# A change to a kernel

A Trainium2 kernel in Tile. Each change is traced through the code before it is run; then its result is given, and at the end why.

## The inputs

From the reference program:

~~~python
D_MODEL = 1024
BATCH = 1
SEQ = 512
DEPTH = 1
CHUNK = 64
LEFT_CHUNKS = 8
BAND = (LEFT_CHUNKS + 1) * CHUNK
N_HEADS = 8
HEAD_DIM = 64
ATTN_W = N_HEADS * HEAD_DIM
CONV_W = D_MODEL // 2
CONV_K = 3
MAX_REL_PAST = 256
NUM_REL = (CHUNK - 1) + MAX_REL_PAST + 1
PLE_DIM = 256
N_GROUPS = 4
EXPERTS_PER_GROUP = 8
N_EXPERTS = N_GROUPS * EXPERTS_PER_GROUP
TOP_K = 2
D_EXPERT = 512
BLK = 128
EPS = 1e-6
IN_WIDTHS = [ATTN_W, ATTN_W, ATTN_W, CONV_W, CONV_W, CONV_W, D_MODEL, D_MODEL]
IN_TOTAL = sum(IN_WIDTHS)
SPLITS = [int(v) for v in np.cumsum(IN_WIDTHS)[:-1]]
DEPTH_2 = 2
N_META = 16
N_A_LAYERS = DEPTH_2 // 2
N_B_LAYERS = DEPTH_2 - N_A_LAYERS
POOL_WINDOWS = (2, 4, 8, 16)
N_POOL_GROUPS = len(POOL_WINDOWS)
POOL_GROUP_DIM = D_MODEL // N_POOL_GROUPS
N_Q_HEADS = D_MODEL // HEAD_DIM
N_KV_HEADS = max(1, N_Q_HEADS // 8)
GROUP = N_Q_HEADS // N_KV_HEADS
ATTN_DIM = N_Q_HEADS * HEAD_DIM
KV_DIM = N_KV_HEADS * HEAD_DIM
WINDOW = 128
BLOCK = 128
N_BUCKETS = 32
def setup_inputs(seed=0):
    out = dict(first_inputs(seed))
    for name, value in second_inputs(seed + 1).items():
        if name != "x":
            out[name + "_2"] = value
    return out
def setup_inputs(seed=0):
    import zlib
    import numpy as np
    out = dict(_drawn_inputs(seed))
    spreads = {}
    factors = {'g_q': 6.283,
     'g_k': 4.637,
     'b_group': 41.143,
     'b_router': 3.684,
     'g_ple': 30.944,
     'b_ple_gate': 32.838,
     'b_k_2': 51.991,
     'b_q_2': 5.808,
     'sinks_2': 8.0}
    for name, (base, spread) in spreads.items():
        noise = np.random.default_rng([zlib.crc32(name.encode()), seed]).standard_normal(out[name].shape)
        drawn = base * np.exp(spread * noise) if base else spread * noise
        out[name] = __import__('jax').numpy.asarray(drawn.astype(out[name].dtype))
    for name, factor in factors.items():
        out[name] = (out[name] * factor).astype(out[name].dtype)
    return out
~~~

## The kernel

This version passes the check below. Parts that the changes do not touch are left out, as marked.

~~~python
import math
from collections import deque
from contextlib import ExitStack
import numpy as np
import concourse.bass as bass
import concourse.tile as tile
from concourse import mybir
from concourse.masks import make_identity
F32 = mybir.dt.float32
F32R = mybir.dt.float32r
F16 = mybir.dt.float16
BF16 = mybir.dt.bfloat16
I32 = mybir.dt.int32
AF = mybir.ActivationFunctionType
OP = mybir.AluOpType
AX = mybir.AxisListType
P = 128
D = 1024
S = 512
NT = S // P
KC = D // P
EPS = 1e-6
NEG = -1e30
N_META = 16
L2 = S + N_META
HALF = L2 // 2
D_FF = 2816
FC = D_FF // P
N_E = 32
U = 2048
SL = 64
WIDE = {"wide": 6, "wide2": 2}
TURN = 2
# ... lines 34 to 39 stand in the diff
def bcast(ap, n):
    return bass.AP(tensor=ap.tensor, offset=ap.offset, ap=[[0, n]] + [list(x) for x in ap.ap])
class Rows:
    def __init__(self, net, ats):
        self.net, self.nc, self.ats = net, net.nc, ats
    def choose(self, j):
        n = len(self.ats)
        if j == 0:
            self.one = self.net.picks.tile([P, NT, 2, SL], F32, tag="one", name="one", bufs=2)[:, :, :n]
        self.nc.vector.tensor_tensor(self.one[:, :, j], self.net.slot[:, None, :].to_broadcast([P, NT, SL]),
                                     self.ats[j][:, :, None].to_broadcast([P, NT, SL]), OP.is_equal)
    def gather(self, k0):
        n = len(self.ats)
        if k0 % 4 == 0:
            self.ps = self.net.tmp()[:, :4 * n * SL].rearrange("p (k a) -> p k a", k=4)
        for k in range(k0, k0 + 2):
            for t in range(NT):
                self.nc.tensor.matmul(self.ps[:, k % 4], self.net.n2[t][:, k * P:(k + 1) * P],
                                      self.one[:, t].rearrange("p j s -> p (j s)"), start=t == 0, stop=t == NT - 1)
    def split(self, k0):
        n = len(self.ats)
        if k0 == 0:
            self.x = self.net.pw.tile([P, 2, KC, 2 * SL], F32R, tag="xT", name="xT", bufs=2)[:, :n]
        x = self.x[:, :, k0:k0 + 4].rearrange("p j k a -> p k j a")
        self.net.split(x[:, :, :, :SL], x[:, :, :, SL:], self.ps.rearrange("p k (j s) -> p k j s", j=n))
class Block:
    def __init__(self, net, pool, rows, j, si, y2):
        self.net, self.nc, self.pool = net, net.nc, pool
        self.rows, self.j, self.si, self.y2 = rows, j, si, y2
        self.ps, self.sb, self.py = [None, None], [None, None], None
    def mm(self, i, k0, w, n=4):
        if k0 == 0:
            self.ps[i] = self.net.acc()
        for r in range(n):
            for k, x in enumerate(w(r)):
                kc = k0 + r
                self.nc.tensor.matmul(self.ps[i], self.rows.x[:, self.j, kc], x, start=kc + k == 0, stop=kc == KC - 1 and k == 1)
    def evac(self, i):
        sb = self.sb[i] = self.pool.tile([P, 4, P], F32, tag="gu", name="gu")
        self.nc.scalar.copy(sb.rearrange("q fc p -> q p fc"), self.ps[i].rearrange("q (p fc) -> q p fc", fc=4))
    def fold(self, i):
        if i == 0:
            self.pt = self.net.tmp()
        for fc in range(4):
            c0 = 256 * i + SL * fc
            self.nc.tensor.matmul(self.pt[:, c0:c0 + SL], self.sb[i][:, fc], self.net.sel, start=True, stop=True)
    def silu(self):
        self.hd = self.pool.tile([P, 256], F32, tag="hd", name="hd")
        self.nc.scalar.activation(self.hd, self.pt[:, 0:256], AF.Silu)
    def mult(self):
        self.nc.vector.tensor_tensor(self.hd, self.pt[:, 256:512], self.hd, OP.mult)
# ... lines 91 to 98 stand in the diff
                for k, x in enumerate(w(fc - f0, slice(512 * hf, 512 * hf + 512))):
                    self.nc.tensor.matmul(self.py[hf], self.hT[:, fc], x, start=fc + k == 0, stop=fc == 3 and k == 1)
    def add(self):
        self.ys = self.pool.tile([SL, D], F32, tag="ys", name="ys")
        for hf in range(2):
            y = self.ys[:, 512 * hf:512 * hf + 512]
            self.nc.scalar.copy(y, self.py[hf][SL:, :])
            self.nc.vector.tensor_tensor(y, self.py[hf][:SL, :], y, OP.add)
    def scatter(self):
        return self.nc.gpsimd.indirect_dma_start(
            out=self.y2, out_offset=bass.IndirectOffsetOnAxis(ap=self.si(), axis=0), in_=self.ys, in_offset=None,
            bounds_check=2 * S - 1, oob_is_err=False)
class Net:
    def __init__(self, ctx, tc, a):
        self.ctx, self.tc, self.nc, self.a = ctx, tc, tc.nc, a
        nc = self.nc
        pool = lambda name, bufs, **k: ctx.enter_context(tc.tile_pool(name=name, bufs=bufs, **k))
        self.const = pool("const", 1)
        self.small = pool("small", 4)
        self.ps = pool("ps", 1, space=bass.MemoryType.PSUM)
        self.dram = pool("scratch", 1, space=bass.MemoryType.DRAM)
        self.wp = pool("wp", 1)
        self.keep = pool("keep", 1, reuse_waits="tile")
        self.front = ExitStack()
        self.wide = self.front.enter_context(tc.tile_pool(name="wide", bufs=1, reuse_waits="tile"))
        self.n_ = 0
        self.wr, self.wn, self.raw_wide, self.cut_wide = 0, 0, (0,), (0,)
        c = self.const
        self.ident = c.tile([P, P], F32, name="ident")
        make_identity(nc, self.ident)
        self.mhalf = c.tile([P, 8], F32, name="mhalf")
        nc.gpsimd.memset(self.mhalf, -0.5)
        self.eps = c.tile([P, 8], F32, name="eps")
        nc.gpsimd.memset(self.eps, EPS)
        self.h = self.rows()
    def rows(self):
        x = []
        for _ in range(2):
            self.n_ += 1
            y = self.keep.tile([P, 2 * D], F32, tag="h", bufs=2, name=f"h{self.n_}")
            x += [y[:, :D], y[:, D:]]
        return x
    def acc(self, name="acc"):
        self.n_ += 1
        return self.ps.tile([P, 512], F32, tag="acc", bufs=6, name=f"{name}{self.n_}")
    def tmp(self, name="tmp"):
        self.n_ += 1
        return self.ps.tile([P, 512], F32, tag="tmp", bufs=2, name=f"{name}{self.n_}")
    def load(self, src, shape):
        ra, rb = shape
        assert ra * rb <= U
        self.n_ += 1
        at = self.raw_wide[self.wr % len(self.raw_wide)]
        if at == 1:
            raw = self.slab8()
        elif at == 2:
            raw = self.keep.tile([P, 4 * L2], F32, tag="y", bufs=2, name=f"raw{self.n_}")
        elif at == 3:
            raw = self.keep.tile([P, 2 * D], F32, tag="h", bufs=2, name=f"raw{self.n_}")
        else:
            raw = self.wp.tile([P, U], F32, tag="raw", bufs=2, name=f"raw{self.n_}")
        raw = raw[:, :ra * rb]
        self.wr += 1
        self.nc.sync.dma_start(raw.rearrange("p (a b) -> p a b", a=ra), src)
        step = min(ra, U // 2 // rb)
        return raw, shape, step, [None] * -(-ra // step)
    def slab8(self, tag="wide"):
        self.n_ += 1
        return self.wide.tile([P, U], F32, tag=tag, bufs=WIDE[tag], name=f"{tag}{self.n_}")
    def pair(self, tag="wide"):
        return [self.slab8(tag).bitcast(F32R).rearrange("p (a b) -> p a b", a=4) for _ in range(2)]
    def conv(self, w, i):
        raw, (ra, rb), step, parts = w
        k = min(step, ra - i * step)
        self.n_ += 1
        if self.cut_wide[self.wn % len(self.cut_wide)]:
            x = self.slab8("wide2").bitcast(F32R)
            t = [x[:, :U // 2], x[:, U // 2:]]
        else:
            t = [self.wp.tile([P, U // 2], F32R, tag=tag, bufs=4, name=f"{tag}{self.n_}") for tag in ("whi", "wlo")]
# ... lines 179 to 188 left out
    def parts(self, w):
        return lambda r, cs=slice(None): [x[:, r % w[2], cs] for x in w[3][r // w[2]]]
# ... lines 191 to 202 left out
    def rstd(self, ss, rows, n, eps=True, out=None):
        r = self.small.tile([P, 8], F32, tag="rstd", bufs=8, name="rstd")[:rows, :n] if out is None else out
# ... lines 205 to 213 left out
    def gain(self, pool, src, rows=P, tag="gain", bufs=2):
# ... lines 215 to 218 left out
    def to_feature(self, x, rows, to, col):
        nc = self.nc
        for q in range(2):
            ps = self.tmp()
# ... lines 223 to 227 left out
    def mixer(self):
        nc, tc, a = self.nc, self.tc, self.a
        nT2 = [self.pair() for _ in range(2)]
        nT = lambda kc, cs=slice(None): [x[:, kc % 4, cs] for x in nT2[kc // 4]]
# ... lines 232 to 234 left out
        with tc.tile_pool(name="mx_e", bufs=2, reuse_waits="tile") as pe:
# ... lines 236 to 238 left out
            gm = [self.acc() for _ in range(2)]
            for t in range(NT):
# ... lines 241 to 249 left out
                for hf in range(2):
                    cs = slice(512 * hf, 512 * hf + 512)
# ... lines 252 to 255 left out
        at = ExitStack()
# ... lines 257 to 275 left out
        def tok_group(c0, halves=None, first=None):
            ps = [self.acc() for _ in range(NT)]
            for u in range(2):
# ... lines 279 to 281 left out
                for j0 in range(0, 4, n):
                    for t in range(NT):
                        for j in range(j0, j0 + n):
                            kc = 4 * u + j
                            self.mm3(ps[t], nT(kc, slice(t * P, (t + 1) * P)), w(j), kc == 0, kc == KC - 1)
# ... lines 287 to 290 left out
        def qk(j, dst, ps):
            x4 = pa.tile([P, NT, S], F32, tag="PT", name="x4", bufs=1)
            out = []
            for t in range(NT):
# ... lines 295 to 303 left out
                def turn(t=t, x=x):
                    pst = self.tmp()
# ... lines 306 to 314 left out
        for t, ps in enumerate(tok_group(1024, ks)):
            nc.vector.tensor_tensor(vt[:, t], ps, bb[:, 2], OP.add)
        rel = a["rel1"]
        for h in range(8):
# ... lines 319 to 323 left out
            for t in range(NT):
                n = P * (t + 1)
                pss = self.tmp()
# ... lines 327 to 336 left out
                pst = self.tmp()
# ... lines 338 to 341 left out
            pso = self.tmp()
# ... lines 343 to 346 left out
        def feat_group(c0):
            w = self.weight(w_in[:, :, c0:c0 + 256], (8, 256))
            out = []
            for m in range(2):
                ps = self.acc()
                for kc in range(KC):
                    self.mm3(ps, w(kc, slice(m * P, (m + 1) * P)), nT(kc),
# ... lines 354 to 384 left out
        for g in range(4):
# ... lines 386 to 391 left out
            for nm, c0, bc in (("a", 3072, 24), ("c", 4096, 32)):
                w = self.weight(w_in[:, :, c0 + 256 * g:c0 + 256 * (g + 1)], (8, 256))
                for m in range(2):
                    ps = self.acc()
                    for kc in range(KC):
                        self.mm3(ps, w(kc, slice(m * P, (m + 1) * P)), nT(kc),
# ... lines 398 to 402 left out
            for nm, wsrc, src in (("a", w_pa, ya), ("c", w_pc, yc)):
                w = self.weight(wsrc[:, :, 256 * g:256 * (g + 1)], (4, 256))
                for m in range(2):
                    ps = self.acc()
                    for kc in range(4):
                        self.mm3(ps, w(kc, slice(m * P, (m + 1) * P)), [x[:, kc] for x in src],
# ... lines 409 to 413 left out
    def head(self):
# ... lines 415 to 418 left out
        ps = [self.acc() for _ in range(NT)]
# ... lines 420 to 441 left out
    def out_tile(self, t, k0, k1):
        if k0 == 0:
            self.po = self.acc()
# ... lines 445 to 453 left out
    def logit_rows(self, t):
        nT = self.nT[:, t % 2]
        for q in range(2):
            ps = self.tmp()
# ... lines 458 to 461 left out
    def logits(self, t):
        nT = self.nT[:, t % 2]
        ps = self.acc()
# ... lines 465 to 468 left out
    def logits_out(self, t):
        ps = self.acc()
# ... lines 471 to 486 left out
    def embed(self):
        for u in range(2):
            ps = self.acc().rearrange("p (k b) -> p k b", k=2)
# ... lines 490 to 495 left out
        for hf in range(2):
            for t in range(NT):
                ps = self.acc()
# ... lines 499 to 502 left out
    def warm(self, n):
        ps = self.acc()
# ... lines 505 to 510 left out
        before = pe.tile([P, P], BF16, name="before", bufs=1)
        nc.vector.tensor_scalar(before, iof, 0.0, None, op0=OP.is_gt)
        ones = pe.tile([P, P], BF16, name="ones", bufs=1)
        nc.vector.memset(ones, 1.0)
        slot = self.slot = pr.tile([P, SL], F32, name="slot", bufs=1)
        nc.gpsimd.iota(slot, pattern=[[1, SL]], base=1, channel_multiplier=0, allow_small_or_imprecise_dtypes=True)
# ... lines 517 to 519 left out
        tokv = self.tokv = pr.tile([P, 2, NT], F32, name="tokv", bufs=1)
        nc.gpsimd.iota(tokv, pattern=[[S, 2], [P, NT]], base=1, channel_multiplier=1,
                       allow_small_or_imprecise_dtypes=True)
        self.ones, self.before, self.rank = ones, before, rank
    def route(self):
        nc, pe, pr, lg, rank = self.nc, self.rt, self.pr, self.lg, self.rank
        ones, before, slot, tokv = self.ones, self.before, self.slot, self.tokv
        V, G = nc.vector, nc.gpsimd
        T = lambda shape, name: pe.tile([P] + shape, F32, name=name, bufs=1)
        bc = lambda x, n: x[:, :, None].to_broadcast([P, NT, n])
        gl, el = lg[:, :, 0:4], lg[:, :, 4:36]
        gm, w1_ = T([NT], "gm"), T([NT, 4], "w1_")
        em, g1, first = T([NT, N_E], "em"), T([NT, 4], "g1"), T([3, NT], "first")
        oh = self.oh = [pr.tile([P, NT, N_E], F32, name=f"oh{k}", bufs=1) for k in range(2)]
        top = [T([NT], "top0"), T([NT], "top1")]
        mem = pe.tile([P, NT, N_E], BF16, name="mem", bufs=1)
        def pick(ts):
            n = ts.stop - ts.start
            bc = lambda x, m: x[:, ts, None].to_broadcast([P, n, m])
            rk = lambda m: rank[:, None, :m].to_broadcast([P, n, m])
            def first_of(x, to, best, at, m):
                V.tensor_reduce(best[:, ts], x, AX.X, OP.max)
                yield
                if n == 1:
                    V.scalar_tensor_tensor(to, x, best[:, ts], rk(m), op0=OP.is_equal, op1=OP.mult)
                else:
                    V.tensor_tensor(to, x, bc(best, m), OP.is_equal)
                    yield
                    V.tensor_tensor(to, to, rk(m), OP.mult)
                yield
                V.tensor_reduce(at[:, ts], to, AX.X, OP.max)
                yield
                V.tensor_tensor(to, rk(m), bc(at, m), OP.is_equal)
                yield
            g, e = g1[:, ts], em[:, ts]
            yield from first_of(gl[:, ts], g, gm, first[:, 2], 4)
            V.tensor_scalar(g, g, -1.0, -NEG, op0=OP.add, op1=OP.mult)
            yield
            V.tensor_tensor(e.rearrange("p t (g e) -> p t g e", g=4), el[:, ts].rearrange("p t (g e) -> p t g e", g=4),
                            g[:, :, :, None].to_broadcast([P, n, 4, 8]), OP.add)
            yield
            for k in range(2):
                o = oh[k][:, ts]
                yield from first_of(e, o, top[k], first[:, k], N_E)
                if k == 0:
                    V.scalar_tensor_tensor(e, o, NEG, e, op0=OP.mult, op1=OP.add)
                    yield
            V.tensor_tensor(mem[:, ts], oh[0][:, ts], oh[1][:, ts], OP.add)
        chains = [pick(slice(0, 2)), pick(slice(2, 3)), pick(slice(3, 4))]
        def turns(n, k):
            for _ in range(n):
                for x in chains[:k]:
                    next(x, None)
        turns(3, 1)
        turns(10, 2)
        yield
        turns(20, 3)
        pps = self.tmp()
        pv = pps.rearrange("p (a b) -> p a b", b=N_E)
        for t in range(NT):
            for u in range(t + 1):
                nc.tensor.matmul(pv[:, t], before if u == t else ones, mem[:, u], start=u == 0, stop=u == t)
        for u in range(NT):
            nc.tensor.matmul(pv[:, NT], ones, mem[:, u], start=u == 0, stop=u == NT - 1)
        at = self.at = pr.tile([P, NT, N_E], F32, name="at", bufs=1)
        V.scalar_tensor_tensor(at, pv[:, 0:NT], 1.0, mem, op0=OP.add, op1=OP.mult)
        cnt = pe.tile([P, N_E], F32, name="cnt", bufs=1)
        V.tensor_copy(cnt, pv[:, NT])
        self.cnt = cnt
        yield
        vv = pe.tile([P, 2, NT, N_E], F16, name="vv", bufs=1)
        pos = []
        for k in range(2):
            t1 = pe.tile([P, NT, N_E], F32, tag="t1", name="t1")
            G.tensor_tensor(t1, at, oh[k], OP.mult)
            pos.append(T([NT], f"pos{k}"))
            V.tensor_reduce(pos[k], t1, AX.X, OP.add)
            G.tensor_tensor(vv[:, k], oh[k], bc(tokv[:, k], N_E), OP.mult)
        sm = [x.rearrange("p t e -> p (t e)").bitcast(F16).rearrange("p (t s) -> p t s", t=NT) for x in (em, t1)]
        for k in range(2):
            for t in range(NT):
                G.tensor_scalar(sm[k][:, t], slot, pos[k][:, t:t + 1], None, op0=OP.is_equal)
        yield
        ips = self.tmp()
        for k in range(2):
            for t in range(NT):
                nc.tensor.matmul(ips[:SL, :N_E], sm[k][:, t], vv[:, k, t], start=k + t == 0,
                                 stop=k == 1 and t == NT - 1)
        self.si = pr.tile([SL, N_E], I32, name="si", bufs=1)
        self.indices(pe, ips[:SL, :N_E], self.si, N_E)
        yield
        V.tensor_tensor(w1_, gl, bc(gm, 4), OP.subtract)
        nc.scalar.activation(w1_, w1_, AF.Exp)
        den = T([NT], "den")
        V.tensor_reduce(den, w1_, AX.X, OP.add)
        e2, w = T([NT], "e2"), self.w
        V.tensor_tensor(e2, top[1], top[0], OP.subtract)
        nc.scalar.activation(e2, e2, AF.Exp)
        dd = T([NT], "dd")
        V.scalar_tensor_tensor(dd, e2, 1.0, den, op0=OP.add, op1=OP.mult)
        V.reciprocal(w[0], dd)
        V.tensor_tensor(w[1], w[0], e2, OP.mult)
        yield
        ex = self.ex = pr.tile([P, N_E], F32, name="ex", bufs=1)
        ex2 = T([N_E], "ex2")
        G.tensor_scalar(ex, cnt, float(SL), None, op0=OP.is_gt)
        for b in range(2 * SL, S, SL):
            G.tensor_scalar(ex2, cnt, float(b), None, op0=OP.is_gt)
            G.tensor_tensor(ex, ex, ex2, OP.add)
        tot = T([1], "tot")
        V.tensor_reduce(tot, ex, AX.X, OP.add)
        self.toti = pr.tile([P, 1], I32, name="toti", bufs=1)
        V.tensor_copy(self.toti, tot)
    def indices(self, pool, v, si, n):
        V = self.nc.vector
        f = pool.tile([SL, N_E], F32, tag="ixf", name="ixf")[:, :n]
        V.tensor_scalar(f, v, 0.0, 4096.0, op0=OP.is_equal, op1=OP.mult)
        V.scalar_tensor_tensor(si, v, -1.0, f, op0=OP.add, op1=OP.add)
    def moe(self):
        nc, tc, a = self.nc, self.tc, self.a
        pr = self.picks = self.pr
        self.w = [self.const.tile([P, NT], F32, name=f"wch{k}") for k in range(2)]
        y2 = self.dram.tile([2 * S, D], F32, name="y2")
        sel = self.sel = pr.tile([P, SL], F32, name="sel")
        src = {"g": a["w1"], "u": a["w3"], "d": a["w2"]}
        raws, ready = deque(), deque()
        todo = deque(range(6 * N_E))
        def load():
            if todo:
                e, i = divmod(todo.popleft(), 6)
                nm, u = "gud"[i // 2], i % 2
                rows, cols = (KC, 512) if nm in "gu" else (4, D)
                v = src[nm][e].rearrange("(p k) n -> p k n", k=rows)
                raws.append(self.load(v[:, u * rows // 2:(u + 1) * rows // 2], (rows // 2, cols)))
        def conv(i=None):
            if i != 1:
                self.conv(raws[0], 0)
            if i != 0:
                w = raws.popleft()
                self.conv(w, 1)
                load()
                ready.append(self.parts(w))
        with tc.manual_schedule():
            self.route_consts()
            nc.vector.tensor_tensor(sel, self.ident[:, :SL], self.ident[:, SL:], OP.add)
            self.wr, self.wn, self.raw_wide, self.cut_wide = 0, 0, RAW_WIDE, CUT_WIDE
            self.out_tile(0, 0, KC)
            for _ in range(8):
                load()
            conv()
            self.out_tile(1, 0, KC)
            self.logit_rows(0)
            self.out_tile(2, 0, KC)
            self.logit_rows(1)
            self.logits(0)
            load()
            conv()
            self.out_tile(3, 0, KC)
            self.logits_out(0)
            self.logit_rows(2)
            self.logits(1)
            self.logits_out(1)
            self.logits(2)
            self.logits_out(2)
            self.logit_rows(3)
            route = self.route()
            next(route)
            self.logits(3)
            self.logits_out(3)
            self.warm(WARM_ROUTE)
            load()
            load()
            load()
            next(route)
            pairs = [Rows(self, [self.at[:, :, e + j] for j in range(2)]) for e in range(0, N_E, 2)]
            for x in pairs[:2]:
                for j in range(2):
                    x.choose(j)
            self.mx.close()
            es = ExitStack()
            pw = self.pw = es.enter_context(tc.tile_pool(name="moew", bufs=1, reuse_waits="tile"))
            conv()
            for k0 in (0, 4):
                pairs[0].gather(k0)
                pairs[0].gather(k0 + 2)
                pairs[0].split(k0)
        blk = [Block(self, pw, pairs[e // 2], e % 2, lambda e=e: self.si[:, e:e + 1], y2) for e in range(N_E)]
        scat = []
        def finish(b):
            b.add()
            st = b.scatter()
            for o in scat:
                tc.declare_no_dep(st.ins, o.ins, reason="each slot has a row of its own")
            scat.append(st)
        def expert(e):
            b = blk[e]
            nxt = pairs[e // 2 + 1] if e + 2 < N_E else None
            k0 = 4 * (e % 2)
            w = ready.popleft
            more = (lambda: next(route, None)) if e == 0 else (lambda: None)
            b.mm(0, 0, w())
            more()
            if e:
                conv()
            if e and e != TURN:
                finish(blk[e - 1])
# ... lines 726 to 731 stand in the diff
            conv()
            more()
            if e == N_E - 1:
                self.embed_load()
                self.h = self.rows()
                for t in range(NT):
                    nc.sync.dma_start(self.h[t], self.hd[t * P:(t + 1) * P])
                self.tail.st.tick(2)
            b.mm(1, 4, w())
# ... lines 741 to 754 stand in the diff
            if nxt:
                nxt.split(k0)
# ... lines 757 to 763 stand in the diff
            more()
        with tc.manual_schedule():
            for e in range(TURN):
                expert(e)
            finish(blk[TURN - 1])
        n_more = nc.values_load(self.toti[0:1, 0:1], min_val=0, max_val=15)
        with tc.If(n_more > 0):
            self.more_blocks(n_more, pw, y2)
        with tc.manual_schedule():
            for e in range(TURN, N_E):
                expert(e)
            self.wproj = [self.embed_weight(hf) for hf in range(2)]
            finish(blk[-1])
            y = [self.keep.tile([P, 4 * L2], F32, tag="y", bufs=2, name=f"proj{i}") for i in range(2)]
            proj = self.proj = [y[t // 2][:, D * (t % 2):D * (t % 2) + D] for t in range(NT)]
            self.embed()
        es.close()
        self.front.close()
        return y2, proj
    def more_blocks(self, n_more, pw, y2):
        nc, tc, a = self.nc, self.tc, self.a
        V = nc.vector
        es = ExitStack()
        pe = es.enter_context(tc.tile_pool(name="more", bufs=1, reuse_waits="tile"))
        T = lambda shape, name: pe.tile([P] + shape, F32, name=name)
        j = T([1], "mj")
        V.memset(j, 0.0)
        io = T([N_E], "mio")
        nc.gpsimd.iota(io, pattern=[[1, N_E]], base=0, channel_multiplier=0, allow_small_or_imprecise_dtypes=True)
        cum = T([N_E], "mcum")
        V.tensor_copy(cum[:, 0:1], self.ex[:, 0:1])
        for e in range(1, N_E):
            V.tensor_tensor(cum[:, e:e + 1], cum[:, e - 1:e], self.ex[:, e:e + 1], OP.add)
        with tc.For_i(0, n_more, 1):
            le, ej, oe, fb = T([N_E], "mle"), T([1], "mej"), T([N_E], "moe_"), T([1], "mfb")
            V.tensor_scalar(le, cum, j, None, op0=OP.is_le)
            V.tensor_reduce(ej, le, AX.X, OP.add)
            V.tensor_scalar(oe, io, ej, None, op0=OP.is_equal)
            V.tensor_tensor(le, cum, self.ex, OP.subtract)
            V.tensor_tensor(le, le, oe, OP.mult)
            V.tensor_reduce(fb, le, AX.X, OP.add)
            V.tensor_tensor(fb, j, fb, OP.subtract)
            V.tensor_scalar(fb, fb, float(SL), float(SL), op0=OP.mult, op1=OP.add)
            V.tensor_scalar(j, j, 1.0, None, op0=OP.add)
            eji = pe.tile([P, 1], I32, name="meji")
            V.tensor_copy(eji, ej)
            on, at, val = self.rt.tile([P, NT, N_E], F32, tag="t1", name="mon"), T([NT], "mat"), T([2, NT], "mval")
            one = oe[:, None, :].to_broadcast([P, NT, N_E])
            V.tensor_tensor(on, self.at, one, OP.mult)
            V.tensor_reduce(at, on, AX.X, OP.add)
            V.tensor_scalar(at, at, fb, None, op0=OP.subtract)
            for k in range(2):
                V.tensor_tensor(on, self.oh[k], one, OP.mult)
                V.tensor_reduce(val[:, k], on, AX.X, OP.add)
            V.tensor_tensor(val, val, self.tokv, OP.mult)
            V.tensor_tensor(val[:, 0], val[:, 0], val[:, 1], OP.add)
            si = pe.tile([SL, 1], I32, name="msi")
            x = Rows(self, [at])
            x.choose(0)
            b = Block(self, pw, x, 0, lambda: si[:, 0:1], y2)
            ips = self.tmp()
            for t in range(NT):
                nc.tensor.matmul(ips[:SL, 0:1], x.one[:, t, 0], val[:, 0, t:t + 1], start=t == 0, stop=t == NT - 1)
            self.indices(pe, ips[:SL, 0:1], si, 1)
            e = nc.values_load(eji[0:1, 0:1], engines=(mybir.EngineType.SP,), min_val=0, max_val=N_E - 1)
            def part(src):
                raw = pe.tile([P, 512], F32, tag="mraw", name="mraw")
                w = [pe.tile([P, 512], F32R, tag=f"mw{i}", name=f"mw{i}") for i in range(2)]
                nc.sync.dma_start(raw, src)
                self.split(w[0], w[1], raw)
                return w
            W = {"g": a["w1"], "u": a["w3"], "d": a["w2"]}
            for k0 in (0, 4):
                x.gather(k0)
                x.gather(k0 + 2)
                x.split(k0)
            for i, nm in enumerate("gu"):
                v = W[nm][bass.ds(e, 1)].rearrange("o (p kc) c -> p (o kc) c", kc=KC)
                for kc in range(KC):
                    w = part(v[:, kc])
# ... lines 844 to 850 left out
            for fc in range(4):
                w = [part(v[:, fc, 512 * hf:512 * hf + 512]) for hf in range(2)]
                b.down(fc, lambda r, cs: w[cs.start // 512], 1)
# ... lines 854 to 862 left out
class Clock:
    LAG, GRAIN = 0.14, 16
    def __init__(self):
        self.at, self.floor, self.cur = {}, 0.0, 0.0
        self.tiles, self.rings = {}, {}
    def reset(self):
        self.at, self.floor, self.cur = {}, 0.0, 0.0
# ... lines 870 to 874 left out
    def add(self, t, bufs=None):
# ... lines 876 to 879 left out
        if bufs is not None:
# ... lines 881 to 884 left out
        self.tiles[t.name] = np.full((2, n // self.GRAIN + 1), free)
# ... lines 886 to 894 left out
        at = np.array([x.offset % row if row > 1 else 0])
# ... lines 896 to 911 left out
    def start(self, eng, ins, outs):
        return self.first(eng, *[[p for p in map(self.part, x) if p is not None] for x in (ins, outs)])
    def op(self, eng, dur, ins, outs, late=0.0, chain=False):
        ins, outs = [[p for p in map(self.part, x) if p is not None] for x in (ins, outs)]
        t = self.first(eng, ins, [] if chain else outs)
        self.at[eng] = end = t + dur
# ... lines 918 to 951 left out
class Engine:
    def __init__(self, real, name, clock):
        self.real, self.name, self.clock, self.ident = real, name, clock, None
    def __getattr__(self, m):
        f = getattr(self.real, m)
        def call(*a, **k):
            if self.ident is not None and k.get("start", True) and a[0].shape[0] == P and a[0].shape[-1] >= P:
# ... lines 959 to 963 left out
    def warm(self, a):
        c, ident = self.clock, self.ident
        wait = c.start("tensor", a[1:], []) - c.start("tensor", [], a[:1])
        if wait > IDLE:
            out = a[0][:, :P]
            for _ in range(int(WARM * wait / 0.107)):
# ... lines 970 to 973 left out
        self.real, self.bufs, self.clock = real, bufs, clock
    def tile(self, *a, bufs=None, **k):
        bufs = bufs or self.bufs
# ... lines 977 to 986 left out
class Stream:
    RING, RAW = 4, 2
    def __init__(self, net, nc, clock):
        self.net, self.nc, self.pool, self.clock = net, nc, net.wp, clock
        self.units, self.order = [], []
        self.raw, self.left, self.live, self.ready = {}, {}, {}, {}
        self.todo = deque()
        self.n_load = self.n_conv = self.n_take = self.n_free = self.low = 0
    def unit(self, src, ra, rb, by="row", fix=None):
        n = -(-ra * rb // (U // 2))
        cut = []
        for i in range(n):
            if by == "row":
                k = -(-ra // n)
                cut.append((slice(i * k, min(ra, (i + 1) * k)), slice(0, rb)))
            else:
                k = rb // n
                cut.append((slice(0, ra), slice(i * k, (i + 1) * k)))
# ... lines 1005 to 1023 left out
    def tick(self, n=1):
        for _ in range(n):
# ... lines 1026 to 1030 left out
    def fill(self):
        c = self.clock
        while self.todo:
            eng, key, _ = self.todo[0]
# ... lines 1035 to 1047 left out
        at = [rs.start] if self.units[u][3] else None
# ... lines 1049 to 1073 left out
    def take(self, n):
        out = []
        for _ in range(n):
# ... lines 1077 to 1081 left out
    def free(self, parts):
        for p in parts:
            assert self.live.pop(self.n_free) is p
            self.n_free += 1
        self.pump()
class Rest:
    def __init__(self, net, out):
        self.net, self.tc, self.a, self.out = net, net.tc, net.a, out
# ... lines 1090 to 1095 left out
        self.rings, self.n_acc, self.held = {}, 0, None
        self.st = Stream(net, self.nc, self.clock)
        self.halves = [slice(0, 256), slice(256, L2)]
# ... lines 1099 to 1125 left out
    def turn(self):
        if self.st.low:
            self.st.fill()
        while self.sides and min(self.sides)[0] <= self.clock.now and (
                self.held is None or self.n_acc - self.held <= 4):
# ... lines 1131 to 1135 left out
    def main(self, *gens):
        for g in gens:
            self.clock.cur = self.clock.now
            for _ in g:
                self.turn()
    def until(self, *what):
        while not all(k in self.done for k in what):
# ... lines 1143 to 1161 left out
    def acc(self):
        place = self.claim("acc", 6)
        self.n_acc += 1
        return self.net.acc(), place.append
    def tmp(self):
        place = self.claim("tmp", 2)
        return self.net.tmp(), place.append
    def main_acc(self):
        if self.held is None:
            self.held = self.n_acc
        ps, place = self.acc()
# ... lines 1173 to 1176 left out
    def tile(self, tag, bufs, shape, dt=F32):
        self.n_ += 1
        return self.pool.tile(shape, dt, tag=tag, bufs=bufs, name=f"{tag}_{self.n_}")
# ... lines 1180 to 1207 left out
    def post_add(self, parts, rows, hs, g, done=None, ends=()):
        V = self.V
        sums = [self.square(x, rows) if s is None else s for _, x, s in parts]
# ... lines 1211 to 1215 left out
        for cs, x, _ in parts:
            V.scalar_tensor_tensor(x, x, r, g[:rows, cs], op0=OP.mult, op1=OP.mult)
            V.tensor_tensor(hs[:rows, cs], x, hs[:rows, cs], OP.add)
            if done is not None:
# ... lines 1220 to 1223 left out
    def pre(self, tile, g):
        hs, rows, col = tile
# ... lines 1226 to 1234 left out
        for q in range(2):
            yield from self.room("tmp", 2)
            v, end = self.tmp()
# ... lines 1238 to 1244 left out
            if g is None:
# ... lines 1246 to 1272 left out
    def combine(self, y2):
# ... lines 1274 to 1279 left out
        for t in range(NT):
# ... lines 1281 to 1283 left out
            for q in range(2):
                cs = slice(512 * q, 512 * q + 512)
# ... lines 1286 to 1292 left out
    def features(self, t):
        h = self.net.h[t]
        s = self.square(h, P)
        for q in range(2):
            yield from self.room("tmp", 2)
            v, end = self.tmp()
# ... lines 1299 to 1305 left out
        self.net.rstd(s, P, 1, out=self.rg[:, t:t + 1])
        self.mark(("n", t))
        yield
    def gate(self, then):
        for hf in range(2):
            self.until(("n", 0))
            w = []
            for ts in ((0,), (1,), (2, 3)) if hf == 0 else ((0,), (1,), (2,), (3,)):
                self.until(*[("n", t) for t in ts])
                self.held = self.n_acc
                banks = [self.acc() for _ in ts]
                for kc in range(KC):
                    if len(w) <= kc // 2:
                        w += self.st.take(1)
                    for t, (ps, _) in zip(ts, banks):
# ... lines 1321 to 1330 left out
    def gate_out(self, t, hf, ps, end):
        cs = slice(512 * hf, 512 * hf + 512)
# ... lines 1333 to 1363 left out
    def bands(self):
        own, other = [self.tile("kt", 2, [P, L2]) for _ in range(2)]
# ... lines 1366 to 1370 left out
    def pool_tile(self, tile, prev, before, gains):
        nc, V = self.nc, self.V
        hs, rows, col = tile
        if rows == P and self.proj is not None:
            yield ("h", col // P, 1)
        yield ("begun",)
        if before is not None:
# ... lines 1378 to 1381 left out
        keep = self.slab()[:rows]
# ... lines 1383 to 1390 left out
        if prev is not None:
# ... lines 1392 to 1394 left out
        for q in range(2):
            yield from self.room("tmp", 2)
            ps, end = self.tmp()
            for j in range(4):
                kc = 4 * q + j
                g = kc // 2
                ks = slice(kc * P, (kc + 1) * P)
# ... lines 1402 to 1413 left out
        for q in range(2):
            yield from self.room("acc", 6)
            ps, end = self.acc()
# ... lines 1417 to 1422 left out
            parts.append((slice(512 * q, 512 * q + 512), ps[:rows], None))
        self.mark(("c", col))
        yield
        yield from self.post_add(parts, rows, hs, gains[0], ends=ends)
        yield from self.pre(tile, gains[1])
        self.mark(("f0", col))
# ... lines 1429 to 1432 left out
    def up(self, f0, f1, cols, act):
        for f in range(f0, f1):
# ... lines 1435 to 1440 left out
            for cs in cols:
# ... lines 1442 to 1444 left out
                for w in (wg, wu):
                    pss.append(self.acc())
                    yield from self.chain(pss[-1][0][:, :n], [([x[:, kc] for x in w], [x[:, kc, cs] for x in self.x])
                                                              for kc in range(KC)])
                if cs is cols[-1]:
# ... lines 1450 to 1472 left out
    def plan_down(self, lay, f0, f1):
        wdn = self.a["w_down"][lay].rearrange("(fc p) n -> p fc n", p=P)
        for dq in range(4):
            self.st.add(self.st.unit(wdn[:, f0:f1, 256 * dq:256 * dq + 256], f1 - f0, 256, "col"))
    def down(self, f0, f1, cols, act, yT, first):
        for c in range(KC):
            w, = self.st.take(1)
            for cs in cols:
                ps = self.main_acc()[:, :cs.stop - cs.start]
                for f in range(f0, f1):
                    self.reach(act, f, cs)
                    self.mm3(ps, [x[:, f - f0] for x in w], [x[:, cs] for x in act[f]], f == f0, f == f1 - 1)
                    yield
                if cs is cols[-1]:
                    self.st.free([w])
                y = yT[c // 4].rearrange("p (a b) -> p a b", a=4)[:, c % 4, cs]
                if first:
                    self.nc.scalar.copy(y, ps)
                else:
                    self.V.tensor_tensor(y, ps, y, OP.add)
                self.held = None
    def plan_down_tokens(self, lay, f0, f1):
        wdn = self.a["w_down"][lay].rearrange("(fc p) n -> p fc n", p=P)
        for hf in range(2):
            for u in range(f0, f1, 4):
                v = min(u + 4, f1)
                self.st.add(self.st.unit(wdn[:, u:v, 512 * hf:512 * hf + 512], v - u, 512))
    def down_tokens(self, f0, f1, act, yt, first, last):
        for hf in range(2):
            cs = slice(512 * hf, 512 * hf + 512)
            nh = (f1 - f0) // 2
            by_tile = last is not None and hf == 1
            ps = {} if by_tile else {t: self.main_acc() for t in range(NT)}
            def step(t, i, w):
                for k in range(2):
                    f = f0 + 2 * i + k
                    ts = slice(t * P, (t + 1) * P)
                    self.reach(act, f, ts)
                    self.mm3(ps[t], [x[:, ts] for x in act[f]], [x[:, k] for x in w],
                             f == f0, f == f1 - 1)
            def end(t):
# ... lines 1514 to 1520 left out
                if last is not None:
# ... lines 1522 to 1540 left out
    def to_window(self, tile, yT, g):
        hs, rows, col = tile
        parts, ends = [], []
        for q in range(2):
            yield from self.room("acc", 6)
            ps, end = self.acc()
# ... lines 1547 to 1550 left out
            parts.append((slice(512 * q, 512 * q + 512), ps[:rows], None))
        yield
        yield from self.post_add(parts, rows, hs, g, ends=ends)
# ... lines 1554 to 1574 left out
    def window_consts(self):
        nc, a = self.nc, self.a
        self.kT = [self.tile("kt", 2, [P, L2]) for _ in range(2)]
# ... lines 1578 to 1594 left out
    def kv(self, cs, tiles):
# ... lines 1596 to 1598 left out
        for nm in range(2):
# ... lines 1600 to 1606 left out
            else:
                for g in range(2):
                    gs = slice(64 * g, 64 * g + 64)
# ... lines 1610 to 1615 left out
        for t, col, rows in tiles:
            ps, end = self.tmp()
# ... lines 1618 to 1624 left out
    def q(self, half):
        cs = slice(256 * half, 256 * half + 256)
# ... lines 1627 to 1639 left out
    def heads(self, t, hq, d):
# ... lines 1641 to 1643 left out
        k0 = n - P
        g = hq // 2
        hs = slice(4 * hq + d, 4 * hq + 4, 2)
# ... lines 1647 to 1654 left out
        yield from self.room("acc", 6)
        ps, end = self.acc()
# ... lines 1657 to 1685 left out
        yield from self.room("tmp", 2)
        ps, end = self.tmp()
# ... lines 1688 to 1700 left out
        yield from self.room("acc", 6)
        ps, end = self.acc()
        vp = self.vt[NT] if t == 0 else self.vt[t - 1]
        gs = slice(64 * g, 64 * g + 64)
# ... lines 1705 to 1717 left out
    def o_proj(self, ts, bo, then):
        ss, mix = {}, None
        for hf in range(2):
            cs = slice(512 * hf, 512 * hf + 512)
            w = self.st.take(4)
            for t in ts:
                self.until(*[("a", t, i, d) for i in range(4) for d in range(2)])
                if mix is None:
# ... lines 1726 to 1740 left out
    def plan(self):
        self.plan_rows(self.a["w_ple_gate"], self.scaled("gp"))
        for lay, plan_down in ((0, self.plan_down), (1, self.plan_down_tokens)):
# ... lines 1744 to 1746 left out
            for f0, f1 in self.groups:
                for f in range(f0, f1, 2):
                    self.plan_up(lay, f)
                plan_down(lay, f0, f1)
# ... lines 1751 to 1757 left out
    def run(self, y2, proj):
        nc, a, net, st = self.nc, self.a, self.net, self.st
# ... lines 1760 to 1763 left out
        for nm, bufs in (("ps", 1), ("small", 4), ("keep", 1), ("wp", 1)):
# ... lines 1765 to 1772 left out
        H, Q, F = self.halves, [slice(0, 256), slice(256, S)], [slice(0, S)]
        self.state, self.proj = {}, proj
        g = []
        def begin():
            yield ("pool",)
            self.means = [self.tile("big", 2, [P, D], F32R) for _ in range(2)]
# ... lines 1779 to 1784 left out
        if y2 is not None:
# ... lines 1786 to 1794 left out
        if y2 is not None:
            self.main(self.gate(then))
        else:
            self.mark(("y", 1))
            for _ in range(2):
# ... lines 1800 to 1803 left out
        self.until(("f0", 0), ("f0", P))
# ... lines 1805 to 1807 left out
        self.until(("f0", 2 * P), ("f0", 3 * P), ("f0", S))
# ... lines 1809 to 1811 left out
        yT = [self.ybuf() for _ in range(2)]
        self.main(self.down(0, 8, H, act, yT, True))
        act = {}
        self.main(self.up(8, 16, H, act), self.down(8, 16, H, act, yT, False))
        act = {}
        self.main(self.up(16, 22, H, act), self.down(16, 22, H[1:], act, yT, False))
# ... lines 1818 to 1820 left out
        self.main(self.down(16, 22, H[:1], act, yT, False))
# ... lines 1822 to 1825 left out
        self.oT = [self.act4() for _ in range(2)]
        self.scores = [x[:, i] for x in [self.big().rearrange("p (a k b) -> p a k b", a=2, k=2) for _ in range(2)]
# ... lines 1828 to 1830 left out
        rows = [(t, P * t, P) for t in range(NT)] + [(NT, S, N_META)]
        self.main(self.kv(H[1], rows[2:]))
        for _ in range(4):
# ... lines 1834 to 1837 left out
        def after(t, m, s0, s1):
            yield from self.post_add([(slice(0, 512), m[:, :512], s0), (slice(512, D), m[:, 512:], s1)], P,
# ... lines 1840 to 1849 left out
        yt = [self.ybuf() for _ in range(2)]
# ... lines 1851 to 1855 left out
        def last(t, y, hf):
            cs = slice(512 * hf, 512 * hf + 512)
            ss[t, hf] = self.square(y[:, cs], P)
            if hf:
                rows = slice(t * P, (t + 1) * P)
                self.side(self.post_add([(slice(0, 512), y[:, :512], ss[t, 0]), (slice(512, D), y[:, 512:], ss[t, 1])],
# ... lines 1862 to 1913 left out
        net = Net(ctx, tc, a)
        net.mixer()
        net.head()
        net.tail = Rest(net, out)
        net.tail.gp = net.const.tile([P, KC], F32, name="gplec")
# ... lines 1919 to 1932 left out
~~~

## The check

Each version is built for the chip and then run in the instruction-level simulator with its race detector on. The run must end, and the outputs must be finite and agree with the reference within bounds. A version can fail by a data race, a semaphore race, a deadlock, NaN or inf, wrong values, a read of memory that it has not written, or a refusal by the build. The simulator fills memory that was never written with NaN and refuses most reads of bytes that still belong to an earlier tile. Tile gives a tile its slot at its first write; tiles of one tag take their slots in the order in which the code first writes them, while other ready work may be reordered; a deadlock over slots is found when the kernel is built.

## Change 1, to the kernel above

~~~diff
--- before.py
+++ after.py
@@ -34,6 +34,7 @@
 AHEAD, LOW, HURRY = 0.5, 2, 3.0
 WARM_ROUTE = 48
 WARM_FIRST = 22
+BUSY = 6
 IDLE, WARM = 0.5, 0.5
 RAW_WIDE = (1, 1, 1, 1, 0, 0, 2, 2, 3, 3, 1, 1)
 CUT_WIDE = (1, 1, 0, 0, 0, 0)
@@ -91,8 +92,12 @@
     def hid_split(self):
         self.hT = self.pool.tile([P, 4, 2 * SL], F32R, tag="hT", name="hT")
         self.net.split(self.hT[:, :, :SL], self.hT[:, :, SL:], self.hd.rearrange("p (a b) -> p a b", a=4))
+    def busy(self, n, w):
+        self.py = [self.net.acc() for _ in range(2)]
+        for i in range(n):
+            self.nc.tensor.matmul(self.py[i % 2], self.rows.x[:, self.j, 0], w(0, slice(0, 512))[0], start=True, stop=True)
     def down(self, f0, w, n=2):
-        if f0 == 0:
+        if self.py is None:
             self.py = [self.net.acc() for _ in range(2)]
         for fc in range(f0, f0 + n):
             for hf in range(2):
@@ -726,6 +731,8 @@
             b.mm(0, 4, w())
             conv()
             b.evac(0)
+            if nxt:
+                nxt.gather(k0)
             b.mm(1, 0, w())
             b.fold(0)
             conv()
@@ -741,14 +748,12 @@
             b.evac(1)
             b.silu()
             if nxt:
-                nxt.gather(k0)
+                nxt.gather(k0 + 2)
             b.fold(1)
             b.mult()
             if e + 1 < N_E:
                 conv(0)
             b.hid_split()
-            if nxt:
-                nxt.gather(k0 + 2)
             more()
             if e + 1 < N_E:
                 conv(1)
@@ -757,7 +762,9 @@
             if k0 and e + 3 < N_E:
                 for j in range(2):
                     pairs[e // 2 + 2].choose(j)
-            b.down(0, w())
+            wd = w()
+            b.busy(BUSY, wd)
+            b.down(0, wd)
             if e + 1 < N_E:
                 conv()
             b.down(2, w())
~~~

### Trace

1. The diff, hunk by hunk.
 - The constant `BUSY = 6` is added.
 - `busy` is added to `Block`. It takes two "acc" PSUM tiles as `self.py` and issues 6 matmuls into them. The test in `down` becomes `self.py is None`.
 - `nxt.gather(k0)` moves up, from after `b.silu()` to between `b.evac(0)` and `b.mm(1, 0, w())`. It takes a "tmp" PSUM tile.
 - `nxt.gather(k0 + 2)` moves from after `hid_split` to the place between `silu` and `fold(1)`.
 - `wd = w()` is taken once, and passed to `busy` and then to `down(0, wd)`.

2. Operands of `busy`. `self.rows.x[:, self.j, 0]` is [128, 128] F32R, the stationary operand that `mm` already uses. For a "d" weight, `load` gets shape (2, 1024), so `step = min(2, 1024 // 1024) = 1`, and `w(0, slice(0, 512))[0]` is the 512-column high half of part 0. That part is already converted when it enters `ready`, as `conv` appends only after both parts. The output is [128, 512] F32, one bank. Legal.

3. Does the junk in `py` reach the result? `down` starts each half with `start=fc + k == 0`, on fc 0, k 0. By the Trainium skill's PSUM page, such a first matmul clears the written bits of the bank in the quadrants it writes and overwrites. Its 128 rows and 512 columns cover all that `busy` wrote, and TensorE matmuls complete in program order. The junk is gone before `add` reads.

4. Does `self.py is None` hold for each caller? Every `Block` sets `py` to None in its constructor. In `expert`, `busy` sets it before `down(0, wd)`. In `more_blocks` the first `down` call, fc 0, allocates and the other three reuse. The "acc" tag has 6 slots, and one block uses two for `ps` and two for `py`, as before.

5. Do the moved gathers read written data? For e = 0, `nxt` is `pairs[1]`, whose `choose` ran for `pairs[:2]` before the experts. For e = 2, `pairs[2]` was chosen at the end of e = 1 by `pairs[e // 2 + 2].choose(j)`. Each `split(k0)` still comes after both gathers. The data is in place.

6. The "tmp" tag has `bufs=2`. Lifetimes in an ordinary expert, e = 1: `gather(4)` takes one slot until `split(4)`; `fold(0)` takes the other through `self.pt = self.net.tmp()` until `mult`. Two live tiles in two slots fit. The next expert's gather can take the slot of `pt`, last read by this one's `mult`, which stands earlier in the order.

7. Is there a third "tmp" in any expert? For e = 0, `more` advances `route`. Two `next(route)` calls precede the experts: the first stops after `turns(10, 2)`, the second after `V.tensor_copy(cnt, pv[:, NT])`. Four segments remain, matching four `more()` calls. The first, after `mm(0, 0)`, builds `vv` and `sm`. The second, after `fold(0)` and two `conv()`, runs `ips = self.tmp()`, eight matmuls into it, and `indices`.

8. Slots at that second `more()`, old order: `pt` was live and `ips` took the other slot, `indices` released it, and `gather(0)` followed after `silu`. At most two were live.

9. New order, e = 0: `gather(0)` writes its tile first (slot one, released by `split(0)` near the end of the expert). `fold(0)` writes `pt` (slot two). Then `ips` needs a third slot. Which release can come?
 - `pt` is last read by `mult`, which reads columns 256 to 511 written by `fold(1)`. `fold(1)` needs `mm(1, 4)`. Both are TensorE work after the `ips` matmuls.
 - The gather tile is last read by `split(0)`, which needs `gather(2)`, also TensorE work after the `ips` matmuls.

10. Could the scheduler move that later work ahead of `ips`? `fold(1)` does not depend on `ips`, so free reordering could help. But the loop `for e in range(TURN): expert(e)` stands inside `with tc.manual_schedule():`, which by its name and use keeps the written order. The internals of that context are not printed. With the order kept, the first `ips` matmul waits for a slot whose release lies behind it on the same engine: a cycle.

11. Other places: `more_blocks` uses `tmp` for `ips`, then gathers, then the block's folds, in an order that the diff leaves alone. For e = 30 and 31 `nxt` is None and no gather runs. Neither adds a fault.

12. Weighed: the extra matmuls are harmless, and the moved gathers read valid data. The one fault is in expert 0, where gather tile, `pt` and `ips` need three of two "tmp" slots, with both releases behind `ips`. It depends on no runtime data and would be found as the slots are assigned. The forecast is a deadlock at the build.

Verdict before the run: it deadlocks (chance of passing: 4 in 100).

### Result

The version deadlocked.

~~~text
DeadlockException: Deadlock detected!
Tile tmp324_3195 (needed by I-3196, InstMatmult from kernel.py::611) is waiting for a slot of tag 'tmp' of pool 'ps' (bufs=2); all of that tag's slots are held by tmp315_3152, tmp317_3170.
Tile raw329_3253 (needed by I-3254, InstDMACopy from kernel.py::167) is waiting for a slot of tag 'y' of pool 'keep' (bufs=2); all of that tag's slots are held by raw263_2682, raw264_2684.
If the tiles on a line above must be live at the same time, raise bufs= for their tag or give some of them another tag.
  line 1936, in kernel: with tile.TileContext(nc) as tc:
~~~

## Trying a fix

Step 9 found this: tmp324 is `ips` in `route`, at line 611, while tmp315 (the gather) and tmp317 (`pt`) hold both "tmp" slots. The raw329 line is likely fallout. Repair: give `ips` an "acc" slot, keeping the early gather.

~~~diff
--- before.py
+++ after.py
@@ -606,5 +606,5 @@
                 G.tensor_scalar(sm[k][:, t], slot, pos[k][:, t:t + 1], None, op0=OP.is_equal)
         yield
-        ips = self.tmp()
+        ips = self.acc()
         for k in range(2):
             for t in range(NT):
~~~

With `ips` in "acc", expert 0 holds two "tmp" tiles. When `ips` is written, `ps[0]` is already evacuated and `ps[1]` is half accumulated, so two of six "acc" slots are live; `py` comes later, after `indices` has read `ips`. Both tags have the same shape and one bank per tile. The remaining risk is a fault that the deadlock hid, such as another slot cycle among the weight tiles, whose order the patch leaves alone. Chance of passing: 90 in 100.

The patched version passed the check.

The pass confirms that moving `ips` to "acc" removes the slot cycle, while both moved gathers and all six `busy` matmuls stay. The raw329 wait went away too, though the patch changes no tile of tag `y`, so that line was fallout and not a second cycle. The patched version was not run on a chip. The patch cures the fault and adds no ordering line. It gives up one "acc" slot while `ips` is live.

## Why change 1 failed

The rule comes from the message and the check's slot rule: a tile waits until a slot of its tag is released, so under a kept order, when all slots of the tag are held, at least one of their releases must be able to come before the first write that needs a slot. Before the change, `gather(k0)` stood after `silu`, past the read of `ips` in `indices`, so `pt` and `ips` filled the two slots and no more.

On a chip. The build stops while the instructions are being ordered, so no program exists and nothing reaches a chip.

The trace in hindsight. The forecast was right. Step 9 decided it, fed by step 7's placing of `ips` in the second `more()`. Step 10 rested on a guess about `tc.manual_schedule()`, whose internals are not printed; the deadlock agrees with it. Step 2 leaned on the split of the d weights as `conv` makes it, partly left out. Steps 2 to 5, on `busy` and the moved gathers, concern code that the patched version keeps with `BUSY = 6`; its pass agrees with them. No second fault was named, and none showed.

To carry over. When code that takes a slot of a tag, or releases one, is moved under a manual order, count the live tiles of that tag at each point crossed, including those taken by an interleaved generator such as `route`.
